# A change to a kernel

A Trainium2 kernel in raw Bass. Each change is traced through the code before it is run; then its result is given, and at the end why.

## The inputs

From the reference program:

~~~python
D_MODEL = 1024
BATCH = 1
SEQ = 512
DEPTH = 1
D_MIX = D_MODEL
D_HG = D_MIX // 2
HG_HEAD_DIM = 128
HG_HEADS = D_HG // HG_HEAD_DIM
D_RG = D_MIX - D_HG
RG_BLOCKS = 8
RG_BLOCK_DIM = D_RG // RG_BLOCKS
RG_CONV_W = 4
RG_CONV_LEFT = RG_CONV_W // 2
RG_C = 8.0
D_FF = 2816
CHUNK = 64
EPS = 1e-6
N_MOD = 9
IN_COLS = 5 * D_HG + 2 * D_RG
kernel_name = "hymba_hgrn2_rglru_macaron_adaln"
~~~

The reference program's inputs, by name, type and shape:

~~~text
x: float32 [1, 512, 1024]
c: float32 [1, 1024]
w_ada: float32 [1, 1024, 9216]
b_ada: float32 [1, 9216]
ffn1_norm: float32 [1, 1024]
ffn1_w1: float32 [1, 1024, 2816]
ffn1_w3: float32 [1, 1024, 2816]
ffn1_w2: float32 [1, 2816, 1024]
mix_norm: float32 [1, 1024]
w_in: float32 [1, 1024, 3584]
hg_lb_fwd: float32 [2, 512]
hg_lb_bwd: float32 [2, 512]
hg_out_norm: float32 [1, 128]
rg_conv_w: float32 [1, 4, 512]
rg_conv_b: float32 [1, 512]
rg_wa_fwd: float32 [1, 8, 64, 64]
rg_ba_fwd: float32 [1, 512]
rg_wx_fwd: float32 [1, 8, 64, 64]
rg_bx_fwd: float32 [1, 512]
rg_lam_fwd: float32 [1, 512]
rg_wa_bwd: float32 [1, 8, 64, 64]
rg_ba_bwd: float32 [1, 512]
rg_wx_bwd: float32 [1, 8, 64, 64]
rg_bx_bwd: float32 [1, 512]
rg_lam_bwd: float32 [1, 512]
w_out: float32 [1, 1024, 1024]
ffn2_norm: float32 [1, 1024]
ffn2_w1: float32 [1, 1024, 2816]
ffn2_w3: float32 [1, 1024, 2816]
ffn2_w2: float32 [1, 2816, 1024]
final_norm: float32 [1024]
~~~

## The kernel

This version passes the check below. Parts that the changes do not touch are left out, as marked.

~~~python
from contextlib import ExitStack
import numpy as np
import concourse.bass as bass
from concourse import mybir
F32 = mybir.dt.float32
F32R = mybir.dt.float32r
U8 = mybir.dt.uint8
ALU = mybir.AluOpType
ACT = mybir.ActivationFunctionType
P = 128
T = 512
D = 1024
FF = 2816
KD = D // P
KF = FF // P
TC = T // P
HEADS = 4
RT = 4
N_MOD = 9
EPS = 1e-6
UNIT = KD * P
# ... lines 22 to 34 left out
EVACS = [sum(w != "v" for w, _ in Z_UNITS[:m + 1]) for m in range(len(Z_UNITS))]
TANH_MIN = -1.0 + 2.0 ** -24
OUT_BLOCKS = ([(k, o) for k in range(6) for o in range(4)] + [(k, o) for k in range(5) for o in (4, 5)]
              + [(k, o) for k in (6, 7) for o in range(4)] + [(k, o) for k in (5, 6, 7) for o in (4, 5)]
# ... lines 39 to 45 stand in the diff
_at = 0
for _name, _n in (("c", 8), ("b_ada", 72), ("norm0", 8), ("norm1", 8), ("norm2", 8), ("norm3", 8),
                  ("lb", 16), ("hg_norm", 1), ("conv_w", 16), ("conv_b", 4), ("ba", 8), ("bx", 8), ("lam", 8)):
# ... lines 49 to 51 left out
def build(nc, xt, wu, wada, vecs_in, bd_in, consts_in, out):
    with ExitStack() as ctx:
        place = [nc.sbuf_base + (-nc.sbuf_base) % 64]
        def at(name, shape, dt, offset):
            n = int(np.prod(shape[1:])) * (1 if dt == U8 else 4)
            return nc.alloc_sbuf_tensor_at(name, shape, dt, offset=offset), offset + (n + 63) // 64 * 64
        def sb(name, shape, dt=F32):
            t, place[0] = at(name, shape, dt, place[0])
            return t
        def sem(name):
            return ctx.enter_context(nc.semaphore(name))
        x = sb("x", [P, KD, T])
        h_at = place[0]
        hhi = sb("hhi", [P, KD, T], F32R)
        hlo = sb("hlo", [P, KD, T], F32R)
        raw = sb("raw", [P, 2, UNIT])
        whi = sb("whi", [P, 2, UNIT], F32R)
        wlo = sb("wlo", [P, 2, UNIT], F32R)
        vecs = sb("vecs", [P, N_VEC])
        ident = sb("ident", [P, P])
# ... lines 72 to 83 stand in the diff
        lbm, omh = small[:, 16:24], small[:, 24:32]
        nomh, omk = small[:, 120:128], small[:, 128:136]
        half_b, half_gain = small[:, 56:72], small[:, 72:73]
        arena = place[0]
        off = arena
        early, off = at("early", [P, BLOCKS, KD, T], F32, off)
        raw2, off = at("raw2", [P, 2, UNIT], F32, off)
        whi2, off = at("whi2", [P, 2, UNIT], F32R, off)
        wlo2, off = at("wlo2", [P, 2, UNIT], F32R, off)
        off = arena
        ghi, off = at("ghi", [P, KF, T], F32R, off)
        glo, off = at("glo", [P, KF, T], F32R, off)
        sq, off = at("sq", [P, 4, T], F32, off)
        silu_sb, off = at("silu_sb", [P, T], F32, off)
# ... lines 98 to 103 stand in the diff
        yhi, _ = at("yhi", [P, KD, T], F32R, h_at)
        ylo, _ = at("ylo", [P, KD, T], F32R, h_at + KD * T * 4)
        off = arena
        vn, off = at("vn", [P, TC, T], F32, off)
        pt, off = at("pt", [P, TC * TC, P], F32, off)
        w3, off = at("w3", [P, 2, 3, T], F32, off)
        cum, off = at("cum", [P, 2, 2, T], F32, off)
        dif, off = at("dif", [P, 2, 2, T], F32, off)
        dec, off = at("dec", [P, 2, 2, T], F32, off)
        qk, off = at("qk", [P, 2, 2, T], F32, off)
        lg, off = at("lg", [P, 2 * 517], F32, off)
        far, off = at("far", [P, 4, P], F32, off)
        tot, off = at("tot", [P, 2, TC], F32, off)
        etot, off = at("etot", [P, 2, 2, TC], F32, off)
        lgend, off = at("lgend", [P, TC], F32, off)
        masks, off = at("masks", [P, 7, P], U8, off)
        resets, off = at("resets", [P, T], F32, off)
        osb, osq = tmp[:, 0, :], tmp[:, 1, :]
        sg, off = at("sg", [P, HEADS, T], F32, off)
        xc, off = at("xc", [P, RT, T], F32, off)
        rxp, off = at("rxp", [P, RT, T + 4], F32, off)
        hr, _ = at("hr", [P, RT, T], F32, off - RT * (T + 4) * 4)
        gg, _ = at("gg", [P, RT, T], F32, off)
        ra, off = at("ra", [P, RT, T], F32, off)
        on, _ = at("on", [P, HEADS, T], F32, off)
        rt, off = at("rt", [P, RT, T], F32, off)
        ri, off = at("ri", [P, RT, T], F32, off)
        mask_f = dif[:].rearrange("p a l t -> p (a l t)")[:, 0:7 * P]
        a2 = tmp
        bd, off = at("bd", [P, 4, RT, P], F32, off)
# ... lines 134 to 142 stand in the diff
            return bank[(6, 6, 0, 6, 7)[n]][:, 0:TC]
        def rb(n):
            return bank[(7, 7, 1, 7, 7)[n]]
# ... lines 146 to 154 stand in the diff
        hi_done, lo_done, unit_used = sem("hi_done"), sem("lo_done"), sem("unit_used")
        ones_set, cs_done, small_done = sem("ones_set"), sem("cs_done"), sem("small_done")
        ada_added, mod_summed, mod_ready = sem("ada_added"), sem("mod_summed"), sem("mod_ready")
# ... lines 158 to 164 stand in the diff
        x_ready, out_ready, stored = sem("x_ready"), sem("out_ready"), sem("stored")
        masks_set = sem("masks_set")
        v_copied, z_evac, rxp_zero = sem("v_copied"), sem("z_evac"), sem("rxp_zero")
        conv_step, xc_ready = sem("conv_step"), sem("xc_ready")
        gates_summed, gate_evac, tanh_done, a_done = sem("gates_summed"), sem("gate_evac"), sem("tanh_done"), sem("a_done")
        a2_done, one_a2, root_done = sem("a2_done"), sem("one_a2"), sem("root_done")
        rg_step, rg_scanned = sem("rg_step"), sem("rg_scanned")
        clamped, k_done, ln_done = sem("clamped"), sem("k_done"), sem("ln_done")
        cum_step, cum_ready, tot_ready, etot_done = sem("cum_step"), sem("cum_ready"), sem("tot_ready"), sem("etot_done")
# ... lines 174 to 180 stand in the diff
            return vecs[:, VEC[name] + i:VEC[name] + i + n]
        def mod(name, i=0, n=1):
            m = MODS.index(name) * KD + i
            return mods[:, m:m + n]
        SHIFT = ("sh1", "sh2", "sh3")
        STEPS = 4 + len(LEVELS)
        STEPS_AT = ([[0], [1, 2]] + [[g + 1] for g in range(2, 10)],
                    [[0, 1], [2], [3, 4], [5, 6], [7], [8, 9], [10]])
        QG_COUNT = {z: 1 + sum(w in "qg" for w, _ in Z_UNITS[:m]) for m, z in enumerate(Z_UNITS) if z[0] in "qg"}
# ... lines 190 to 201 left out
        def _(sp_):
            sp_.dma_start(vecs[:], vecs_in).then_inc(vecs_loaded, 16)
            sp_.dma_start(ident[:], consts_in[:, 0:P]).then_inc(vecs_loaded, 16)
# ... lines 205 to 208 left out
            for q in range(BLOCKS):
                for i in range(4):
                    n = 4 * q + i
                    sp_.dma_start(early[:, q, 2 * i:2 * i + 2, :].rearrange("p k c -> p (k c)"), wada[n]
                                  ).then_inc(first_loaded[n], 16)
# ... lines 214 to 217 left out
            with sp_.Fori(2, N_UNITS // 2) as j:
                for s in range(2):
                    sp_.wait_ge(lo_done, 2 * j + (s - 1))
# ... lines 221 to 227 left out
        def _(pool):
            def add_squares(n, part):
                if part == 0:
                    pool.wait_ge(sq_done, KD * n + 4)
                    nc.gpsimd.tensor_tensor(sq[:, 0:2, :], sq[:, 0:2, :], sq[:, 2:4, :], ALU.add).then_inc(sq_added, 1)
                    pool.wait_ge(sq_added, 4 * n + 1)
                    nc.gpsimd.tensor_tensor(sq[:, 0, :], sq[:, 0, :], sq[:, 1, :], ALU.add).then_inc(sq_added, 1)
                else:
                    pool.wait_ge(sq_done, KD * n + 6)
                    nc.gpsimd.tensor_tensor(sq[:, 0, :], sq[:, 0, :], sq[:, 1, :], ALU.add).then_inc(sq_added, 1)
# ... lines 238 to 259 stand in the diff
                    pool.wait_ge(ada_added, k - 3)
                pool.dma_start(ada[:, k % 4, :], wada[16 + k]).then_inc(ada_loaded[k % 4], 16)
            with pool.Fori(3, N_MOD) as j:
# ... lines 263 to 269 left out
            pool.wait_ge(sq_used, 3 * 2)
# ... lines 271 to 282 left out
            for h in range(HEADS):
# ... lines 284 to 291 left out
                for i, hw in enumerate(LEVELS):
# ... lines 293 to 299 left out
                    nc.gpsimd.tensor_tensor(d5[:, :, :, 0, :], ref, c5[:, :, :, 0, :],
                                            ALU.subtract).then_inc(dif_done, 1)
# ... lines 302 to 310 left out
        def _(act):
            def hi(j, slot):
                act.wait_ge(raw_loaded[slot], 16 if isinstance(j, int) and j == 0 else 16 * j)
                if not (isinstance(j, int) and j == 0):
                    act.wait_ge(unit_used, 2 * j + (slot - 1))
                nc.scalar.activation(whi[:, slot, :], raw[:, slot, :], ACT.Copy).then_inc(hi_done, 1)
            def hi_u(u):
                if u < N_UNITS:
                    hi(u // 2, u % 2)
            def square(n, d):
                act.wait_ge(x_ready, KD * (n - 1) + d + 1)
                act.wait_ge(sq_used, 3 * n + (d >= 4))
                nc.scalar.activation(sq[:, d % 4, :], x[:, d, :], ACT.Square).then_inc(sq_done, 1)
            def root(n):
                act.wait_ge(sq_used, 3 * (n + 1))
                nc.scalar.activation(rms[:], sums(n), ACT.Sqrt, bias=epst[:], scale=1.0 / D).then_inc(rms_done, 1)
            def first_square(d):
                act.wait_ge(x_loaded[d // 2], 16)
                nc.scalar.activation(sq0[:, d, :], x[:, d, :], ACT.Square).then_inc(sq_done, 1)
            def hi_extra(slot):
# ... lines 331 to 350 stand in the diff
                    nc.scalar.activation(hhi[:, d, :], tmp[:, d % 2, :], ACT.Identity,
                                         bias=mod(SHIFT[n], d)).then_inc(hhi_done, 1)
            def hi_second(slot):
                act.wait_ge(raw_loaded[slot], 32)
                act.wait_ge(unit_used, slot + 1)
                nc.scalar.activation(whi[:, slot, :], raw[:, slot, :], ACT.Copy).then_inc(hi_done, 1)
            def up_step(n, f, fp, i):
                j = (U_FFN1, U_FFN2)[n] // 2 + 2 * i + fp
                is_early = isinstance(f, int) and KF * n + f < 2
                if not is_early:
                    hi(j + 1, 0)
# ... lines 362 to 366 left out
                nc.scalar.activation(silu_sb[:], bank[fp], ACT.Silu).then_inc(silu_done, 1)
# ... lines 368 to 372 left out
                nc.scalar.activation(ghi[:, bass.ds(f, 1), :].rearrange("p a t -> p (a t)"), g32[:],
                                     ACT.Copy).then_inc(ghi_done, 1)
# ... lines 375 to 381 left out
            def ffn_down(n):
                norm = (1, 3)[n]
                u0 = (U_FFN1, U_FFN2)[n] + 2 * KF
                if n == 0:
                    act.wait_ge(small_done, 1)
                    nc.scalar.activation(small[:, 32:40], small[:, 32:40], ACT.Exp).then_inc(cs_done, 1)
                    nc.scalar.activation(small[:, 40:56], small[:, 40:56], ACT.Exp).then_inc(cs_done, 1)
                nc.scalar.preload_act_table(ACT.Sqrt)
                for half in range(2):
                    u = u0 + HALF_UNITS * half
                    hi_u(u + 2)
                    if half:
                        for d in range(4):
                            square(norm, d)
                    with act.Fori(0, (PAIR_UNITS if half else HALF_UNITS - 1) // 2) as i:
                        for s in range(2):
                            v = u + 3 + s
                            hi(i + v // 2, v % 2)
                for d in range(4, KD):
                    if d < 7:
                        hi_u(u + PAIR_UNITS + d - 2)
                    square(norm, d)
# ... lines 404 to 424 stand in the diff
            h_upper(1)
            zi = {u: m for m, u in enumerate(Z_UNITS)}
            def z_bank(m):
                act.wait_ge(unit_used, U_MIX + m + 1)
                return bank[m % 2]
            def z_post(m):
                what, i = Z_UNITS[m]
                hi_u(U_MIX + m + 2)
                if what == "v":
                    if i == 3:
                        act.wait_ge(unit_used, U_MIX + m + 1)
                        for c in range(TC):
                            nc.scalar.activation(vn[:, c, :], bank[2 + c], ACT.Copy, scale=0.5).then_inc(v_copied, 1)
                    return
                src = z_bank(m)
                if what == "rx":
                    nc.scalar.activation(rxp[:, i, 2:2 + T], src, ACT.Copy).then_inc(z_evac, 1)
                elif what == "g":
                    nc.scalar.activation(sg[:, i, :], src, ACT.Tanh, scale=0.5).then_inc(z_evac, 1)
                elif what == "gate":
                    act.wait_ge(rg_scanned, RT + i + 1)
                    nc.scalar.activation(gg[:, i, :], src, ACT.Copy).then_inc(z_evac, 1)
                else:
# ... lines 448 to 450 left out
                    slot = {"f": 0, "q": 1, "b": 2}[what]
                    nc.scalar.activation(w3[:, i % 2, slot, :], src, ACT.Tanh, scale=0.5).then_inc(z_evac, 1)
            def logs(h):
                if h:
                    act.wait_ge(cum_ready, 2 * h)
                for lane in range(2):
                    c = 4 * lane + h
                    act.wait_ge(clamped, 2 * h + lane + 1)
                    nc.scalar.activation(lg[:, 517 * lane:517 * lane + T], w3[:, h % 2, 2 * lane, :], ACT.Ln,
                                         bias=lbm[:, c:c + 1], scale=omh[:, c:c + 1]).then_inc(ln_done, 1)
                for lane in range(2):
# ... lines 462 to 464 left out
                    nc.scalar.activation(k, k, ACT.Identity, bias=omk[:, c:c + 1],
                                         scale=nomh[:, c:c + 1]).then_inc(k_done, 1)
            def gate_post(dr, ct):
# ... lines 468 to 471 left out
                nc.scalar.activation(ra[:, ct, :], bank[gate_bank(dr, ct)], ACT.Tanh, bias=half_b[:, gi:gi + 1],
                                     scale=0.5).then_inc(gate_evac, 1)
                nc.scalar.activation(ri[:, ct, :], bank[gate_bank(dr, ct) + 1], ACT.Tanh, bias=half_b[:, 8 + gi:9 + gi],
                                     scale=0.5).then_inc(gate_evac, 1)
                act.wait_ge(gate_evac, 2 * gi + 1)
                nc.scalar.activation(rt[:, ct, :], ra[:, ct, :], ACT.Tanh, bias=sp4[:, gi:gi + 1],
                                     scale=sp4[:, gi:gi + 1]).then_inc(tanh_done, 1)
            def rg_exp(dr, ct):
                gi = RT * dr + ct
                act.wait_ge(tanh_done, gi + 1)
                nc.scalar.activation(ra[:, ct, :], ra[:, ct, :], ACT.Exp, bias=nsp4[:, gi:gi + 1],
                                     scale=nsp4[:, gi:gi + 1]).then_inc(a_done, 1)
# ... lines 484 to 501 left out
            def block_copy(h, s):
# ... lines 503 to 510 left out
                else:
                    p4 = pt[:].rearrange("p (a b) t -> p a b t", a=TC)
                    dst = {1: p4[:, 0:2, 2:4, :], 2: p4[:, 2:4, 0:2, :], 3: pt[:, 0:16:5, :]}[s]
# ... lines 514 to 525 left out
            def o_root(h):
                act.wait_ge(osum_done, h + 1)
                nc.scalar.activation(rms[:], sums(4), ACT.Sqrt, bias=epst[:],
                                     scale=1.0 / P).then_inc(orms_done, 1)
# ... lines 530 to 619 left out
        def _(dve):
            def lo(j, slot):
                dve.wait_ge(hi_done, 2 * j + (slot + 1))
                nc.vector.tensor_tensor(wlo[:, slot, :], raw[:, slot, :], whi[:, slot, :],
                                        ALU.subtract).then_inc(lo_done, 1)
# ... lines 625 to 627 left out
            def ada_add(j, k):
# ... lines 629 to 631 left out
                dst = acc
                if k == 7:
                    dst = fin
# ... lines 635 to 639 left out
                else:
                    nc.vector.scalar_tensor_tensor(dst[:], ada[:, k % 4, :], cs[:, k:k + 1], acc[:], ALU.mult,
                                                   ALU.add).then_inc(ada_added, 1)
            def mod_bias(j):
                dve.wait_ge(mod_summed, j - 1)
                nc.vector.tensor_tensor(mods[:, bass.ds(8 * j, 8)], modp, vecs[:, bass.ds(8 * j + VEC["b_ada"], 8)],
                                        ALU.add).then_inc(mod_ready, 1)
            def add_first_squares(i):
                dve.wait_ge(sq_done, 4 * i + 4)
                a = 4 * i
                nc.vector.tensor_tensor(sq0[:, a:a + 2, :], sq0[:, a:a + 2, :], sq0[:, a + 2:a + 4, :], ALU.add
# ... lines 651 to 673 stand in the diff
                                        of_block(vecs[:, VEC["b_ada"]:VEC["b_ada"] + 2 * KD], q), ALU.add
                                        ).then_inc(block_ready, 1)
                dve.wait_ge(block_ready, 2 * q + 1)
                d = 2 * q
                nc.vector.scalar_tensor_tensor(scale[:, d:d + 2], mod("sc1", d, 2), 1.0, vec("norm0", d, 2), ALU.add,
                                               ALU.mult).then_inc(block_ready, 1)
            def first_tmp(d):
# ... lines 681 to 705 stand in the diff
                for d in range(KD + 1):
                    if d < KD:
                        if d >= 2:
                            dve.wait_ge(hlo_done, KD * n + d - 1)
                        nc.vector.scalar_tensor_tensor(tmp[:, d % 2, :], x[:, d, :], scale[:, KD * n + d:KD * n + d + 1],
                                                       rb(n), ALU.mult, ALU.mult).then_inc(htmp_done, 1)
                    if d:
                        dve.wait_ge(hhi_done, KD * n + d)
                        nc.vector.scalar_tensor_tensor(hlo[:, d - 1, :], tmp[:, (d - 1) % 2, :], mod(SHIFT[n], d - 1),
                                                       hhi[:, d - 1, :], ALU.add, ALU.subtract).then_inc(hlo_done, 1)
            def up_step(n, f, fp, i, mod_j=None):
# ... lines 717 to 727 left out
                nc.vector.tensor_tensor(g32[:], silu_sb[:], bank[2 + fp], ALU.mult).then_inc(gate_prod, 1)
# ... lines 729 to 731 left out
                nc.vector.tensor_tensor(glo[:, bass.ds(f, 1), :].rearrange("p a t -> p (a t)"), g32[:],
                                        ghi[:, bass.ds(f, 1), :].rearrange("p a t -> p (a t)"),
                                        ALU.subtract).then_inc(glo_done, 1)
                for k in ks[2:4]:
                    ada_add(mod_j, k)
            def update(n, d, src):
# ... lines 738 to 742 left out
                nc.vector.scalar_tensor_tensor(x[:, d, :], src, gates[:, KD * n + d:KD * n + d + 1], x[:, d, :],
                                               ALU.mult, ALU.add).then_inc(x_ready, 1)
            def columns(n):
# ... lines 746 to 749 left out
                if sc:
                    nc.vector.scalar_tensor_tensor(scale[:, KD * (n + 1):KD * (n + 2)], mod(sc, 0, KD), 1.0,
                                                   vec(f"norm{n + 1}", 0, KD), ALU.add, ALU.mult).then_inc(cols_ready, 1)
            def ffn_down(n):
# ... lines 754 to 756 left out
                for half in range(2):
                    u = u0 + HALF_UNITS * half
                    lo_u(u + 2)
                    if n == 0 and half == 0:
                        small_values()
                    if half:
                        for d in range(4):
                            update(branch, d, bank[4 + d])
                    with dve.Fori(0, (PAIR_UNITS if half else HALF_UNITS - 1) // 2) as i:
                        for s in range(2):
                            v = u + 3 + s
                            lo(i + v // 2, v % 2)
                for d in range(4, KD):
# ... lines 770 to 779 stand in the diff
                chain[0] += 1
                ins.then_inc(cum_step, 1)
                dve.wait_ge(cum_step, chain[0])
            lam, y_, ym, s_, s2, q_ = (small[:, 8 * i:8 * i + 8] for i in (10, 4, 11, 12, 13, 14))
            lb_e, t8, t9 = small[:, 40:56], small[:, 120:128], small[:, 128:136]
            step(nc.vector.tensor_scalar(lam, vec("lam", 0, 8), -1.0, None, ALU.mult))
            step(nc.vector.tensor_tensor(y_, lam, vec("lam", 0, 8), ALU.min))
            lb0, lb1 = vec("lb", 0, 8), vec("lb", 8, 8)
            step(nc.vector.tensor_tensor(t8, lb0, lb1, ALU.max))
# ... lines 789 to 795 stand in the diff
                step(nc.vector.tensor_tensor(s2, s_, s_, ALU.mult))
                step(nc.vector.tensor_scalar(q_, s2, 1.0 / 17, None, ALU.mult))
                for o in (15, 13, 11, 9, 7, 5, 3):
                    step(nc.vector.scalar_tensor_tensor(q_, q_, 1.0 / o, s2, ALU.add, ALU.mult))
                step(nc.vector.scalar_tensor_tensor(q_, q_, 1.0, s_, ALU.add, ALU.mult))
                step(nc.vector.tensor_scalar(lam, lam, 0.0, None, ALU.max))
                step(nc.vector.scalar_tensor_tensor(q_, q_, 2.0, lam, ALU.mult, ALU.add))
                step(nc.vector.tensor_scalar(nsp4, q_, -4.0, None, ALU.mult))
                step(nc.vector.tensor_scalar(sp4, q_, 4.0, None, ALU.mult))
                step(nc.vector.tensor_scalar(half_b, vec("ba", 0, 16), 0.5, None, ALU.mult))
                step(nc.vector.tensor_scalar(half_gain, vec("hg_norm"), 0.5, None, ALU.mult))
                step(nc.vector.tensor_tensor(t8, lb_e[:, 0:8], lb_e[:, 8:16], ALU.add))
# ... lines 808 to 810 left out
                step(nc.vector.tensor_tensor(t9, lb_e[:, 0:8], lb_e[:, 8:16], ALU.add))
                step(nc.vector.tensor_tensor(t9, t9, lb_e[:, 0:8], ALU.subtract))
                step(nc.vector.tensor_scalar(omh, t9, -0.5, 0.5, ALU.mult, ALU.add))
                step(nc.vector.tensor_tensor(lbm, t9, omh, ALU.add))
# ... lines 815 to 838 stand in the diff
                up_step(0, 2 + fp, fp, 1, 2)
            with dve.Fori(2, 8) as i:
                for fp in range(2):
# ... lines 842 to 890 left out
            def z_post(m):
                what, i = Z_UNITS[m]
                lo_u(U_MIX + m + 2)
                if what in "qg":
                    dst = w3[:, i % 2, 1, :] if what == "q" else sg[:, i, :]
# ... lines 896 to 1004 left out
            for r in range(HEADS):
# ... lines 1006 to 1012 left out
                for g, steps in enumerate(gaps):
# ... lines 1014 to 1019 left out
                        z_post(first + g // 2 - 1)
                    if r == 3 and g in (3, 5):
                        lo_u(U_OUT + g // 2 + 1)
# ... lines 1023 to 1029 stand in the diff
                        one_minus_a2(1, g - 5)
                    if r == 1 and g in (5, 8):
                        recur(1, g // 8)
                    if r == 2 and g in (2, 4):
# ... lines 1034 to 1042 left out
                if r < 3:
                    far_scores(r + 1)
                    z_post(first + 4)
                else:
# ... lines 1047 to 1053 stand in the diff
            columns(1)
            dve.wait_ge(cols_ready, 4)
            for d in range(KD):
# ... lines 1057 to 1063 stand in the diff
                up_step(1, fp, fp, 0)
            with dve.Fori(1, KF // 2) as i:
                for fp in range(2):
                    up_step(1, 2 * i + fp, fp, i)
            ffn_down(1)
            dve.wait_ge(rb_done, 4)
            for d in range(KD):
                nc.vector.scalar_tensor_tensor(outt[:, d, :], x[:, d, :], vec("norm3", d), rb(3), ALU.mult,
                                               ALU.mult).then_inc(out_ready, 1)
        @block.tensor
        def _(pe):
            def three(dst, slot, col, rhi, rlo, start, stop, up=whi, low=wlo):
# ... lines 1076 to 1079 left out
            def up_step(n, f, fp, i):
                j = (U_FFN1, U_FFN2)[n] // 2 + 2 * i + fp
                if isinstance(f, int) and f == 0:
                    for t in range(KD + 2):
                        for s, k in ((0, t), (1, t - 2)):
                            if not 0 <= k < KD:
                                continue
                            if k == 0:
                                pe.wait_ge(lo_done, 2 * j + 1 + s)
                            if s == 0:
                                pe.wait_ge(hlo_done, KD * (0, 2)[n] + k + 1)
# ... lines 1091 to 1119 left out
            def ffn_down(n):
# ... lines 1121 to 1147 left out
                for d in range(4):
                    v = u0 + HALF_UNITS + PAIR_UNITS + d
                    pe.wait_ge(lo_done, v + 1)
# ... lines 1151 to 1154 left out
            def norm_sums(n, part):
                if part == 0 and n:
                    pe.wait_ge(x_ready, KD * (n - 1) + 4)
                if part < 2:
                    pe.wait_ge(sq_added, 4 * n + 2 + 2 * part)
                else:
                    pe.wait_ge(sq_done, KD * n + 8)
                slot = (0, 0, 3)[part]
                for c in range(TC):
                    ins = nc.tensor.matmul(sums(n)[:, c:c + 1], sq[:, slot, c * P:(c + 1) * P], ones[:, 0:1],
                                           start=(part == 0 and c == 0), stop=(part == 2), skip_group_check=True)
                ins.then_inc(sq_used, 1)
            def keep_busy(b, n):
                for _ in range(n):
                    nc.tensor.matmul(bank[b][:, 0:P], ident[:], ones[:], start=True, stop=True)
            def norm_turn(n, b):
                norm_sums(n, 1)
                keep_busy(b, 3)
                norm_sums(n, 2)
                keep_busy(b, 5)
# ... lines 1175 to 1203 stand in the diff
                for c in range(TC):
                    ins = nc.tensor.matmul(sums(0)[:, c:c + 1], sq0[:, 4 * i, c * P:(c + 1) * P], ones[:, 0:1],
                                           start=(i == 0 and c == 0), stop=(i == 1), skip_group_check=True)
                ins.then_inc(sq_used, 1 + i)
            def first_unit(u, ks):
                pe.wait_ge(lo_done, u + 1)
                up, low = ((whi, wlo), (whi2, wlo2))[u // 2]
                for k in ks:
                    pe.wait_ge(hlo_done, k + 1)
                    ins = three(bank[2 * (u % 2) + u // 2], u % 2, k * P, hhi[:, k, :], hlo[:, k, :], k == 0, k == KD - 1,
# ... lines 1214 to 1248 stand in the diff
            for fp in range(2):
                up_step(0, 2 + fp, fp, 1)
            up_step(0, 4, 0, 2)
# ... lines 1252 to 1263 left out
            def z_half(m, part):
                u = U_MIX + m
                what, i = Z_UNITS[m]
                if part == 0:
                    pe.wait_ge(lo_done, u + 1)
                if what == "v":
                    k = 2 * i + part
                    if i == 0:
                        pe.wait_ge(hlo_done, KD + k + 1)
                    elif part == 0:
                        pe.wait_ge(hlo_done, KD + 2 * i + 2)
                    a, b = (w[:, u % 2, part * T:(part + 1) * T] for w in (whi, wlo))
                    for c in range(TC):
                        dst, cc = bank[2 + c], slice(c * P, (c + 1) * P)
# ... lines 1278 to 1306 left out
            def scores(h, s):
# ... lines 1308 to 1312 left out
                dst = bank[4 + (STEPS * h + s) % 2]
# ... lines 1314 to 1332 left out
            def pv(h):
# ... lines 1334 to 1340 left out
                for c in range(TC):
                    ins = nc.tensor.matmul(bank[6], vn[:, c, h * P:(h + 1) * P],
                                           pt[:, 4 * c:4 * c + 4, :].rearrange("p b t -> p (b t)"), start=(c == 0),
                                           stop=(c == TC - 1))
                ins.then_inc(pv_done, 1)
            def o_sums(h):
                pe.wait_ge(osq_done, h + 1)
                if h:
                    pe.wait_ge(on_done, h)
                for c in range(TC):
                    ins = nc.tensor.matmul(sums(4)[:, c:c + 1], osq[:, c * P:(c + 1) * P], ones[:, 0:1], start=True,
# ... lines 1352 to 1360 stand in the diff
                    u = U_OUT + n // 8
                    if n % 8 == 0:
                        pe.wait_ge(lo_done, u + 1)
# ... lines 1364 to 1472 left out
~~~

## The check

Each version is built for the chip and then run in the instruction-level simulator with its race detector on. The run must end, and the outputs must be finite and agree with the reference within bounds. A version can fail by a data race, a semaphore race, a deadlock, NaN or inf, wrong values, a read of memory that it has not written, or a refusal by the build. The simulator fills memory that was never written with NaN and refuses most reads of bytes that still belong to an earlier tile.

## Change 1, to the kernel above

~~~diff
--- before.py
+++ after.py
@@ -39,7 +39,7 @@
               + [(k, o) for o in (6, 7) for k in range(KD)])
 Z_COLUMN = {"q": 0, "f": 512, "b": 1024, "v": 1536, "g": 2048, "rx": 2560, "gate": 3072}
 BLOCKS = 4
-ON_PE = (4, 2, 2, 0)
+COLUMNS = 32
 MODS = ("sc1", "sh1", "g1", "sh2", "sc2", "g2", "sh3", "sc3", "g3")
 MOD_AT = {"sh1": 0, "sc1": 1, "g1": 2, "sh2": 3, "sc2": 4, "g2": 5, "sh3": 6, "sc3": 7, "g3": 8}
 VEC = {}
@@ -72,12 +72,12 @@
         ones = sb("ones", [P, P])
         epst = sb("epst", [P, 1])
         cs = sb("cs", [P, KD])
+        cs32 = sb("cs32", [P, KD, COLUMNS])
         mods = sb("mods", [P, N_MOD * KD])
         scale = sb("scale", [P, 3 * KD])
         gates = sb("gates", [P, 3 * KD])
         rms = sb("rms", [P, TC])
         rinv = sb("rinv", [P, TC])
-        diag = sb("diag", [P, TC, P])
         tmp = sb("tmp", [P, 2, T])
         small = sb("small", [P, 136])
         sp4, nsp4 = small[:, 0:8], small[:, 8:16]
@@ -98,6 +98,7 @@
         g32, off = at("g32", [P, T], F32, off)
         sq0, _ = at("sq0", [P, KD, T], F32, off)
         ada, off = at("ada", [P, 4, D], F32, off)
+        rows, _ = at("rows", [P, 2, T], F32, off)
         acc, off = at("acc", [P, D], F32, off)
         fin, off = at("fin", [P, D], F32, off)
         outt, _ = at("outt", [P, KD, T], F32, arena)
@@ -134,9 +135,8 @@
         psum = ctx.enter_context(nc.psum_tensor("psum", [P, 8, T], F32))
         bank = [psum[:, b, :] for b in range(8)]
         modp = psum[:, 5, 0:8]
-        xr, rbs = sq, g32
         def modq(q):
-            return bank[(5, 4)[q % 2]][:, 0:4]
+            return bank[6][:, 4 + 4 * q:8 + 4 * q]
         def of_block(t, q):
             return t[:, 0:2 * KD].rearrange("p (m d) -> p m d", m=2)[:, :, 2 * q:2 * q + 2]
         def sums(n):
@@ -146,9 +146,8 @@
         vecs_loaded, mix_loaded = sem("vecs_loaded"), sem("mix_loaded")
         x_loaded = [sem(f"x_loaded{i}") for i in range(4)]
         first_loaded = [sem(f"first_loaded{i}") for i in range(4 * BLOCKS)]
-        first_added, block_summed, block_ready, xr_done = (sem("first_added"), sem("block_summed"), sem("block_ready"),
-                                                           sem("xr_done"))
-        rb_copied = sem("rb_copied")
+        rows_done, rows_copied, rows_added = sem("rows_done"), sem("rows_copied"), sem("rows_added")
+        block_summed, block_ready, cs32_zero = sem("block_summed"), sem("block_ready"), sem("cs32_zero")
         extra_loaded = [sem(f"extra_loaded{i}") for i in range(2)]
         ada_loaded = [sem(f"ada_loaded{i}") for i in range(4)]
         raw_loaded = [sem(f"raw_loaded{i}") for i in range(2)]
@@ -158,7 +157,7 @@
         cols_ready = sem("cols_ready")
         sq_done, sq_added, sq_used = sem("sq_done"), sem("sq_added"), sem("sq_used")
         rms_done, rinv_done = sem("rms_done"), sem("rinv_done")
-        diag_done, rb_done, htmp_done = sem("diag_done"), sem("rb_done"), sem("htmp_done")
+        rb_done, htmp_done = sem("rb_done"), sem("htmp_done")
         hhi_done, hlo_done = sem("hhi_done"), sem("hlo_done")
         zq_done, gelu_done = sem("zq_done"), sem("gelu_done")
         silu_done, gate_prod, ghi_done, glo_done = sem("silu_done"), sem("gate_prod"), sem("ghi_done"), sem("glo_done")
@@ -174,7 +173,7 @@
         dif_done, dec_done, qk_done, far_done = sem("dif_done"), sem("dec_done"), sem("qk_done"), sem("far_done")
         scored, blk_copied, blk_masked = sem("scored"), sem("blk_copied"), sem("blk_masked")
         pv_done, osb_done, osq_done, osum_done = sem("pv_done"), sem("osb_done"), sem("osq_done"), sem("osum_done")
-        orms_done, orinv_done, odiag_done, orb_done = sem("orms_done"), sem("orinv_done"), sem("odiag_done"), sem("orb_done")
+        orms_done, orinv_done, orb_done = sem("orms_done"), sem("orinv_done"), sem("orb_done")
         on_step, on_done, yrg_done, yhi_done, y_ready = (sem("on_step"), sem("on_done"), sem("yrg_done"),
                                                          sem("yhi_done"), sem("y_ready"))
         def vec(name, i=0, n=1):
@@ -238,22 +237,7 @@
                     pool.wait_ge(sq_done, KD * n + 7)
                     pool.wait_ge(sq_added, 4 * n + 3)
                     nc.gpsimd.tensor_tensor(sq[:, 0, :], sq[:, 0, :], sq[:, 2, :], ALU.add).then_inc(sq_added, 1)
-            def lower(u, raw, up, low):
-                pool.wait_ge(hi_done, u + 1)
-                nc.gpsimd.tensor_tensor(low[:, u % 2, :], raw[:, u % 2, :], up[:, u % 2, :], ALU.subtract
-                                        ).then_inc(lo_done, 1)
-            def x_rooted(d):
-                nc.gpsimd.tensor_tensor(xr[:, d - 4, :], x[:, d, :], rbs[:], ALU.mult).then_inc(xr_done, 1)
-            for u in range(2):
-                lower(u, raw, whi, wlo)
-            pool.wait_ge(rb_copied, 1)
-            x_rooted(4)
-            x_rooted(5)
-            for u in range(2, 4):
-                lower(u, raw2, whi2, wlo2)
-            x_rooted(6)
-            x_rooted(7)
-            pool.wait_ge(sq_added, 4)
+            pool.wait_ge(sq_used, 3)
             pool.wait_ge(first_loaded[-1], 16)
             for k in range(8):
                 if k >= 4:
@@ -331,20 +315,14 @@
                 act.wait_ge(extra_loaded[slot], 16)
                 nc.scalar.activation(whi2[:, slot, :], raw2[:, slot, :], ACT.Copy).then_inc(hi_done, 1)
             def first_h(d):
-                q = d // 2
-                if d < 4:
-                    act.wait_ge(block_ready, 2 * q + 1)
-                    act.wait_ge(htmp_done, d + 1)
-                    nc.scalar.activation(hhi[:, d, :], tmp[:, d % 2, :], ACT.Identity, bias=mod("sh1", d)
-                                         ).then_inc(hhi_done, 1)
-                else:
-                    act.wait_ge(block_ready, 2 * q + 2)
-                    act.wait_ge(xr_done, d - 3)
-                    nc.scalar.activation(hhi[:, d, :], xr[:, d - 4, :], ACT.Identity, bias=mod("sh1", d),
-                                         scale=scale[:, d:d + 1]).then_inc(hhi_done, 1)
-                    act.wait_ge(hlo_done, d - 1)
-                    nc.scalar.activation(tmp[:, d % 2, :], xr[:, d - 4, :], ACT.Identity, bias=mod("sh1", d),
-                                         scale=scale[:, d:d + 1]).then_inc(htmp_done, 1)
+                act.wait_ge(block_ready, 2 * (d // 2) + 1)
+                act.wait_ge(htmp_done, d + 1)
+                nc.scalar.activation(hhi[:, d, :], tmp[:, d % 2, :], ACT.Identity, bias=mod("sh1", d)).then_inc(hhi_done, 1)
+            def rows_copy(q):
+                act.wait_ge(rows_done, 2 * q + 1)
+                if q >= 2:
+                    act.wait_ge(block_summed, q - 1)
+                nc.scalar.activation(rows[:, q % 2, :], bank[4], ACT.Copy).then_inc(rows_copied, 1)
             def h_upper(n):
                 for d in range(KD):
                     act.wait_ge(htmp_done, KD * n + d + 1)
@@ -404,21 +382,29 @@
                 root(norm)
                 hi_u(u + HALF_UNITS + 1)
             act.wait_ge(vecs_loaded, 32)
+            act.wait_ge(cs32_zero, 1)
+            nc.scalar.activation(cs32[:, :, 0], vec("c", 0, 8), ACT.Silu).then_inc(cs_done, 1)
             nc.scalar.activation(cs[:], vec("c", 0, 8), ACT.Silu).then_inc(cs_done, 1)
             nc.scalar.preload_act_table(ACT.Sqrt)
             for d in range(KD):
                 first_square(d)
             act.wait_ge(ones_set, 2)
+            rows_copy(0)
             root(0)
             hi(0, 0)
+            hi(0, 1)
             first_h(0)
-            hi(0, 1)
             first_h(1)
-            act.wait_ge(htmp_done, 2)
-            nc.scalar.activation(rbs[:], rb(0), ACT.Copy).then_inc(rb_copied, 1)
+            rows_copy(1)
             hi_extra(0)
             hi_extra(1)
-            for d in range(2, KD):
+            for d in range(2, 4):
+                first_h(d)
+            rows_copy(2)
+            for d in range(4, 6):
+                first_h(d)
+            rows_copy(3)
+            for d in range(6, 8):
                 first_h(d)
             ffn_up(0)
             ffn_down(0)
@@ -651,23 +637,10 @@
                                         ).then_inc(sq_added, 1)
                 dve.wait_ge(sq_added, 2 * i + 1)
                 nc.vector.tensor_tensor(sq0[:, a, :], sq0[:, a, :], sq0[:, a + 1, :], ALU.add).then_inc(sq_added, 1)
-            def block_add(q, k):
-                n = sum(KD - ON_PE[i] for i in range(q)) + k - ON_PE[q]
-                half = slice(T * (q % 2), T * (q % 2) + T)
-                dve.wait_ge(first_loaded[4 * q + k // 2], 16)
-                dst = acc[:, half]
-                if k == KD - 1:
-                    dst = fin[:, half]
-                    if q >= 2:
-                        dve.wait_ge(block_summed, q - 1)
-                if k == ON_PE[q]:
-                    if q >= 2:
-                        dve.wait_ge(first_added, n)
-                    nc.vector.tensor_scalar(dst, early[:, q, k, :], cs[:, k:k + 1], None, ALU.mult).then_inc(first_added, 1)
-                else:
-                    dve.wait_ge(first_added, n)
-                    nc.vector.scalar_tensor_tensor(dst, early[:, q, k, :], cs[:, k:k + 1], acc[:, half], ALU.mult,
-                                                   ALU.add).then_inc(first_added, 1)
+            def rows_add(q):
+                dve.wait_ge(rows_done, 2 * q + 2)
+                dve.wait_ge(rows_copied, q + 1)
+                nc.vector.tensor_tensor(rows[:, q % 2, :], rows[:, q % 2, :], bank[5], ALU.add).then_inc(rows_added, 1)
             def block_columns(q):
                 dve.wait_ge(block_summed, q + 1)
                 nc.vector.tensor_tensor(of_block(mods, q), modq(q).rearrange("p (m d) -> p m d", m=2),
@@ -681,25 +654,20 @@
                 dve.wait_ge(block_ready, 2 * (d // 2) + 2)
                 if d >= 2:
                     dve.wait_ge(hlo_done, d - 1)
-                    dve.wait_ge(rb_copied, 1)
                 nc.vector.scalar_tensor_tensor(tmp[:, d % 2, :], x[:, d, :], scale[:, d:d + 1],
-                                               rb(0) if d < 2 else rbs[:], ALU.mult,
+                                               rb(0), ALU.mult,
                                                ALU.mult).then_inc(htmp_done, 1)
             def first_lower(d):
                 dve.wait_ge(hhi_done, d + 1)
-                if d < 4:
-                    nc.vector.scalar_tensor_tensor(hlo[:, d, :], tmp[:, d % 2, :], mod("sh1", d), hhi[:, d, :], ALU.add,
-                                                   ALU.subtract).then_inc(hlo_done, 1)
-                else:
-                    dve.wait_ge(htmp_done, d + 1)
-                    nc.vector.tensor_tensor(hlo[:, d, :], tmp[:, d % 2, :], hhi[:, d, :], ALU.subtract
-                                            ).then_inc(hlo_done, 1)
-            def rms_inverse(n, done, r_done, d_done):
+                nc.vector.scalar_tensor_tensor(hlo[:, d, :], tmp[:, d % 2, :], mod("sh1", d), hhi[:, d, :], ALU.add,
+                                               ALU.subtract).then_inc(hlo_done, 1)
+            def lower_extra(slot):
+                dve.wait_ge(hi_done, 3 + slot)
+                nc.vector.tensor_tensor(wlo2[:, slot, :], raw2[:, slot, :], whi2[:, slot, :], ALU.subtract
+                                        ).then_inc(lo_done, 1)
+            def rms_inverse(n, done, r_done):
                 dve.wait_ge(done, n + 1)
                 nc.vector.reciprocal(rinv[:], rms[:]).then_inc(r_done, 1)
-                dve.wait_ge(r_done, n + 1)
-                nc.vector.tensor_tensor(diag[:], ident[:].unsqueeze(1).broadcast_to([P, TC, P]),
-                                        rinv[:].unsqueeze(2).broadcast_to([P, TC, P]), ALU.mult).then_inc(d_done, 1)
             def h_split(n):
                 dve.wait_ge(rb_done, n + 1)
                 dve.wait_ge(cols_ready, 2 * n)
@@ -770,10 +738,11 @@
                     if d < 7:
                         lo_u(u + PAIR_UNITS + d - 2)
                     update(branch, d, bank[d - 4])
-                rms_inverse((1, 3)[n], rms_done, rinv_done, diag_done)
+                rms_inverse((1, 3)[n], rms_done, rinv_done)
                 lo_u(u + HALF_UNITS + 1)
             nc.vector.memset(ones[:], 1.0).then_inc(ones_set, 1)
             nc.vector.memset(epst[:], EPS).then_inc(ones_set, 1)
+            nc.vector.memset(cs32[:], 0.0).then_inc(cs32_zero, 1)
             dve.wait_ge(vecs_loaded, 32)
             chain = [0]
             def step(ins):
@@ -789,7 +758,7 @@
             step(nc.vector.tensor_tensor(lb_e[:, 0:8], lb0, t8, ALU.subtract))
             nc.vector.tensor_tensor(lb_e[:, 8:16], lb1, t8, ALU.subtract).then_inc(small_done, 1)
             def small_values():
-                dve.wait_ge(cs_done, 3)
+                dve.wait_ge(cs_done, 4)
                 step(nc.vector.tensor_scalar(ym, y_, 2.0, None, ALU.add))
                 step(nc.vector.reciprocal(s_, ym))
                 step(nc.vector.tensor_tensor(s_, s_, y_, ALU.mult))
@@ -815,24 +784,24 @@
                 nc.vector.tensor_scalar(nomh, omh, -1.0, None, ALU.mult)
                 nc.vector.tensor_scalar(omk, lbm, -1.0, 1.0, ALU.mult, ALU.add).then_inc(small_done, 1)
             add_first_squares(0)
-            dve.wait_ge(cs_done, 1)
-            block_add(0, 4)
             add_first_squares(1)
-            for k in range(5, KD):
-                block_add(0, k)
-            rms_inverse(0, rms_done, rinv_done, diag_done)
-            block_columns(0)
-            dve.wait_ge(rb_done, 1)
+            rms_inverse(0, rms_done, rinv_done)
+            rows_add(0)
+            lo(0, 0)
             for q in range(BLOCKS):
-                if q:
-                    for k in range(ON_PE[q], KD):
-                        block_add(q, k)
-                    block_columns(q)
-                if q < 2:
-                    first_tmp(2 * q)
-                    first_tmp(2 * q + 1)
+                block_columns(q)
+                if q == 0:
+                    dve.wait_ge(rb_done, 1)
+                first_tmp(2 * q)
+                first_tmp(2 * q + 1)
                 first_lower(2 * q)
                 first_lower(2 * q + 1)
+                if q == 0:
+                    lo(0, 1)
+                if q < 3:
+                    rows_add(q + 1)
+                if q in (0, 1):
+                    lower_extra(q)
             for fp in range(2):
                 up_step(0, fp, fp, 0)
             for fp in range(2):
@@ -1023,7 +992,7 @@
                     if r < 3 and g == 7:
                         sum_logs(r + 1)
                     if r and g == (6 if r == 3 else 5):
-                        rms_inverse(r - 1, orms_done, orinv_done, odiag_done)
+                        rms_inverse(r - 1, orms_done, orinv_done)
                     if 0 < r < 3 and g == 7:
                         o_norm(r - 1)
                     if r == 0 and 5 <= g < 9:
@@ -1047,7 +1016,7 @@
                     o_norm(2)
                     lo_u(U_OUT + 4)
             y_lower(6)
-            rms_inverse(3, orms_done, orinv_done, odiag_done)
+            rms_inverse(3, orms_done, orinv_done)
             o_norm(3)
             lo_u(U_OUT + 5)
             y_lower(7)
@@ -1057,7 +1026,7 @@
                 if d in (0, 4, 7):
                     lo_u(U_OUT + (6 if d == 0 else 7 if d == 4 else 8))
                 update(1, d, bank[d])
-            rms_inverse(2, rms_done, rinv_done, diag_done)
+            rms_inverse(2, rms_done, rinv_done)
             lo_u(U_OUT + 9)
             h_split(2)
             for fp in range(2):
@@ -1175,29 +1144,35 @@
                 norm_rb(n)
                 if n < 3:
                     keep_busy(b, 11)
+            def spread_roots(dst):
+                for c in range(TC):
+                    ins = nc.tensor.matmul(dst[:, c * P:(c + 1) * P], rinv[:, c:c + 1].broadcast_to([P, P]), ident[:],
+                                           start=True, stop=True)
+                return ins
             def norm_rb(n):
-                pe.wait_ge(diag_done, n + 1)
-                nc.tensor.matmul(rb(n), ones[:], diag[:].rearrange("p c t -> p (c t)"), start=True,
-                                 stop=True).then_inc(rb_done, 1)
+                pe.wait_ge(rinv_done, n + 1)
+                spread_roots(rb(n)).then_inc(rb_done, 1)
             pe.wait_ge(vecs_loaded, 32)
             pe.wait_ge(ones_set, 2)
-            pe.wait_ge(sq_done, 1)
-            def block_direct(q, k):
+            def block_rows(q, r):
                 pe.wait_ge(cs_done, 1)
-                pe.wait_ge(first_loaded[4 * q + k // 2], 16)
-                if q >= 2 and k == 0:
-                    pe.wait_ge(block_ready, 2 * q - 3)
+                if q:
+                    pe.wait_ge((rows_copied, rows_added)[r], q)
+                for g in range(4):
+                    k = 4 * r + g
+                    pe.wait_ge(first_loaded[4 * q + k // 2], 16)
+                    at_ = slice(COLUMNS * g, COLUMNS * g + COLUMNS)
+                    ins = nc.tensor.matmul(bank[4 + r][at_, :], cs32[:, k, :], early[:, q, k, :], start=True, stop=True,
+                                           tile_position=(0, COLUMNS * g))
+                ins.then_inc(rows_done, 1)
+            def block_sums(q):
+                pe.wait_ge(rows_added, q + 1)
+                pe.wait_ge(rms_done, 1)
+                if q:
+                    pe.wait_ge(block_ready, 2 * q - 1)
                 for c in range(4):
-                    nc.tensor.matmul(modq(q)[:, c:c + 1], early[:, q, k, c * P:(c + 1) * P], cs[:, k:k + 1],
-                                     start=(k == 0 and c == 0), stop=False, skip_group_check=True)
-            def block_sums(q):
-                pe.wait_ge(first_added, sum(KD - n for n in ON_PE[:q + 1]))
-                if q >= 2:
-                    pe.wait_ge(block_ready, 2 * q - 3)
-                for c in range(4):
-                    ins = nc.tensor.matmul(modq(q)[:, c:c + 1], fin[:, T * (q % 2) + c * P:T * (q % 2) + (c + 1) * P],
-                                           ones[:, 0:1], start=(ON_PE[q] == 0 and c == 0), stop=(c == 3),
-                                           skip_group_check=True)
+                    ins = nc.tensor.matmul(modq(q)[:, c:c + 1], rows[:, q % 2, c * P:(c + 1) * P], ones[:, 0:1], start=True,
+                                           stop=True)
                 ins.then_inc(block_summed, 1)
             def first_norm_sums(i):
                 pe.wait_ge(sq_added, 2 * i + 2)
@@ -1214,35 +1189,32 @@
                                 up, low)
                 if KD - 1 in ks:
                     ins.then_inc(unit_used, 1)
-            keep_busy(7, 16)
-            block_direct(0, 0)
-            block_direct(0, 1)
+            keep_busy(7, 26)
             first_norm_sums(0)
-            block_direct(0, 2)
-            block_direct(0, 3)
+            keep_busy(7, 2)
+            block_rows(0, 0)
             first_norm_sums(1)
             keep_busy(7, 4)
+            norm_rb(0)
+            block_rows(0, 1)
             block_sums(0)
-            norm_rb(0)
-            keep_busy(4, 10)
+            block_rows(1, 0)
             first_unit(0, range(0, 2))
-            block_direct(1, 0)
-            block_direct(1, 1)
+            block_rows(1, 1)
             first_unit(1, range(0, 2))
             block_sums(1)
-            block_direct(2, 0)
-            block_direct(2, 1)
-            for k in range(2, 4):
-                for u in range(2):
-                    first_unit(u, range(k, k + 1))
+            block_rows(2, 0)
+            first_unit(0, range(2, 4))
+            block_rows(2, 1)
+            first_unit(1, range(2, 4))
+            block_sums(2)
             first_unit(2, range(0, 4))
-            block_sums(2)
-            first_unit(3, range(0, 4))
-            for k in range(4, 6):
-                for u in range(2):
-                    first_unit(u, range(k, k + 1))
+            block_rows(3, 0)
+            block_rows(3, 1)
+            first_unit(3, range(0, 2))
             block_sums(3)
-            for u in range(2, 4):
+            first_unit(3, range(2, 4))
+            for u in range(4):
                 first_unit(u, range(4, 6))
             for u in range(4):
                 first_unit(u, range(6, 8))
@@ -1352,9 +1324,8 @@
                                            stop=True)
                 ins.then_inc(osum_done, 1)
             def o_rb(h):
-                pe.wait_ge(odiag_done, h + 1)
-                nc.tensor.matmul(rb(4), ones[:], diag[:].rearrange("p c t -> p (c t)"), start=True,
-                                 stop=True).then_inc(orb_done, 1)
+                pe.wait_ge(orinv_done, h + 1)
+                spread_roots(rb(4)).then_inc(orb_done, 1)
             def out_blocks(first, behind):
                 for n in range(first, behind):
                     k, o = OUT_BLOCKS[n]
~~~

### Trace

1. The hunks, in order.
 - `ON_PE` goes and `COLUMNS = 32` comes.
 - `cs32` is added and `diag` removed.
 - `rows` is laid at the address of `acc`.
 - `xr` and `rbs` go, and `modq(q)` moves to bank 6, columns 4+4q to 8+4q.
 - Semaphores `rows_done`, `rows_copied`, `rows_added`, `cs32_zero` replace `first_added`, `xr_done`, `rb_copied` and the diag pair.
 - Pool loses `lower` and `x_rooted`, and now waits for `sq_used` 3.
 - ACT gains `rows_copy` and the `cs32` Silu, with a new order.
 - DVE gains `rows_add`, `lower_extra` and the `cs32` memset; `rms_inverse` shrinks; `small_values` waits for `cs_done` 4.
 - PE gains `spread_roots` and `block_rows`; `block_sums` and the issue order change; `o_rb` follows.

2. Space and aliases. `cs32` takes 8·32·4 = 1024 B and `diag` gave up 2048 B, so the arena does not grow. `rows` is 2·512·4 = 4096 B, exactly `acc`. `early`, `raw2`, `whi2`, `wlo2` total 65536+24576 = 90112 B, equal to `ghi`+`glo`, so they stop where `sq` starts. `rows` lies past `sq0`/`ada` (16384 B) and meets neither.

3. Arithmetic of `block_rows`. The memset zeroes all 32 columns, then ACT waits `cs32_zero` 1 and writes column 0. For g = 0..3 the output is `bank[4 + r][32g:32g+32, :]`, K = 128, M = 32, N = 512. Row 32g holds the product for k = 4r+g and the other 31 rows are zero. All 128 partitions of the bank are written, so the copy of a whole bank meets no unwritten byte. `tile_position=(0, 32g)` matches the output's start partition, as the Trainium skill (TensorE: Matmul & The Clock Gate) requires. `rows` is bank 4 plus bank 5, and the ones matmul sums its partitions, giving all eight k. Column c pairs with `of_block` as before.

4. Does the start flag in bank 6 spoil a sum? `sums(0)` accumulates over `first_norm_sums(0)` and `(1)`; between them only banks 7 and 4 are written. `block_sums` comes later, with single finished matmuls. The Trainium skill (PSUM) says a start clears bits, not data, so `sums(0)` and earlier `modq` data stay.

5. Bank conflicts. Bank 6: ACT reads `sums(0)` in `root(0)`, and `block_sums` waits `rms_done` 1. DVE reads `modq(q-1)`, and `block_sums(q)` waits `block_ready` 2q-1, which is the increment on that very read: 1, 3, 5. Bank 4: `block_rows(q,0)` waits `rows_copied` q. Bank 5: `block_rows(q,1)` waits `rows_added` q. Bank 7: after `norm_rb(0)` nothing in the printed opening writes it, and DVE's last `rb(0)` read precedes `hlo_done` 8, which PE needs at k = 7. Units use banks 0, 2, 1, 3. These close.

6. Slots of `rows`. `rows_copy(2)` overwrites slot 0 and waits `block_summed` 1, the read of block 0. `rows_copy(3)` waits 2, the read of block 1. `rows_add(q)` waits both `rows_done` 2q+2 and `rows_copied` q+1. The later `acc` write by `ada_add` follows `block_columns(3)`, which waited `block_summed` 4.

7. Deadlock, opening. ACT's `rows_copy(0)` stands before `root(0)` and needs `rows_done` 1. PE raises it after `first_norm_sums(0)`, which needs DVE's `sq_added` 2 and no root. Then `sq_used` reaches 1+2 = 3, root runs, DVE inverts, and PE does `norm_rb(0)` and `block_rows(0,1)` to `rows_done` 2. DVE's `rows_add(0)` passes, then `lo(0,0)` with `hi_done` 1. `block_sums(0)` passes.

8. Deadlock, q = 1. PE issues `block_rows(1,0)` (count 3) before `first_unit(0, 0..1)`, which needs `lo_done` 1 and `hlo_done` 2. DVE gives the latter in q = 0, with ACT's `first_h(0)`, `(1)` ahead of `rows_copy(1)`. `first_unit(1)` needs `lo_done` 2, from `lo(0,1)` before `rows_add(1)`. `rows_add(1)` needs count 4, issued before that unit. `lower_extra(0)` needs `hi_done` 3, and `hi_extra(0)` follows `rows_copy(1)`.

9. Deadlock, q = 2 and 3. `rows_copy(2)` needs count 5; `block_rows(2,0)` needs `rows_copied` 2 and follows `block_sums(1)`. DVE's `rows_add(2)` needs count 6, behind `first_unit(0, 2..3)` with `hlo_done` 4, already produced. `block_sums(2)` needs `rows_added` 3. `first_unit(2, 0..3)` needs `lo_done` 3. `rows_copy(3)` needs count 7 and follows `first_h(5)`; DVE produces `htmp_done` 6 before `rows_add(3)`. Count 8 needs `rows_added` 3. `first_unit(3)` needs `lo_done` 4 from `lower_extra(1)`. No cycle remains.

10. Removed waits. DVE formerly waited `cs_done` 1 before reading `cs`; now `cs` carries count 2. Its first read is a later `ada_add`, behind `hhi_done` waits on ACT increments issued after the Silu. The skill (TensorE page) gives ScalarE a strict FIFO queue, so this closes. Exps make 3 and 4, matching `cs_done` 4. Pool's `ada` DMA overwrites `sq0`; `sq_used` 3 follows PE's last `sq0` read, and that follows all ACT and DVE accesses. `lo_done` now has one incrementing engine, counts 1 to 4 in order. `htmp_done` still totals 8, all from DVE.

11. `tmp` reuse: `first_tmp(d)` waits `hlo_done` d-1; `first_lower` had waited for ACT's `hhi_done`. Both readers are finished.

12. `spread_roots`. The stationary `rinv[:, c:c+1]` broadcast and `ident` give out[m, n] = `rinv[n, c]`, the old result. Both operands are F32 SBUF, N = 128 each, 2 KiB in all. PE now reads `rinv` directly, so can the next reciprocal overwrite it? It sits where the write of `diag`, also read by PE, sat. `h_split(1)` waits `rb_done` 2 before the heads, and each `o_norm` stands before the next `rms_inverse`. The body of `o_norm` is left out; its consumption of `rb(4)` is unseen. `rms_inverse(2, rms_done…)` comes after `o_norm(3)`, and the last inverse after `h_split(2)`.

13. Forecast: no fault was found. The riskiest new accesses are the column-tiled writes into banks 4 and 5 and the shared bank 6; `pe.wait_ge((rows_copied, rows_added)[r], q)` and `pe.wait_ge(block_ready, 2 * q - 1)` close them. Residual doubt is the builder's view of F32 column tiles and a step-0 stationary operand. A pass is expected.

Verdict before the run: it passes the check (chance of passing: 83 in 100).

### Result

The version passed the check. It also gave the right result on a Trainium2 chip.

## Why change 1 passed

A near version failed with a data race:

~~~text
RaceCondition: Single-core race (core 0)
WRITE(ada_78) without proper synchronization with prior op READ(sq0_77) which is PE instruction #27, but this WRITE is only synchronized with PE instructions through #0. The current op is SDMA packets on SWDGE queue 0 (qPoolDynamic) engines 0,1,2,3,4,5,6,7,8,9,10,11,12,13,14,15 (#0 on engine 0).
Prior Instruction I-2790 :  PE Matmult wait:S[sq_added]>=2 out=[dt.float32@psum_set+3072:[[4096, 128], [1, 1]]] in=[dt.float32@ones_57_set:[[128, 128], [1, 1]], dt.float32@sq0_77_set:[[4096, 128], [1, 128]]] start_tensor_calc=True stop_tensor_calc=False tile_size=(128, 128) tile_position=(0, 0) 
[cut]
~~~

From that version to this one:

~~~diff
--- before.py
+++ after.py
@@ -238,5 +238,5 @@
                     pool.wait_ge(sq_added, 4 * n + 3)
                     nc.gpsimd.tensor_tensor(sq[:, 0, :], sq[:, 0, :], sq[:, 2, :], ALU.add).then_inc(sq_added, 1)
-            pool.wait_ge(sq_added, 4)
+            pool.wait_ge(sq_used, 3)
             pool.wait_ge(first_loaded[-1], 16)
             for k in range(8):
~~~

The weak point is the Pool queue. `sq0` and `ada` are laid at the same offset, 16384 B each, so `pool.dma_start(ada[:, k % 4, :], ...)` overwrites what PE reads in `first_norm_sums`. The line that keeps it right is `pool.wait_ge(sq_used, 3)`: `ins.then_inc(sq_used, 1 + i)` gives 1 + 2 = 3 only after the last matmul over `sq0`.

The near version kept `pool.wait_ge(sq_added, 4)`. That counts DVE's additions, which come before PE's reads. Its message names the pair: WRITE of `ada` against READ of `sq0` by PE instruction #27, a Matmult with wait `sq_added` >= 2. After `keep_busy(7, 26)` that is the first matmul of `first_norm_sums(0)`.

In the kernel before the change the same `sq_added` wait was enough, because Pool had first passed `pool.wait_ge(rb_copied, 1)`. ACT's copy waited `htmp_done` 2, DVE's `first_tmp` stood behind `rb_done` 1, and PE raised that after both sums. The change removes this chain with `x_rooted`. The rule, that a buffer's overwriter must be ordered behind its last reader, is shown by the message; the counts come from the code.

The trace in hindsight. The forecast was right. Step 10 decided it: it named the `ada` DMA over `sq0` and closed it with `sq_used` 3, which follows PE's last read. It did not name the removed `rb_copied` wait as the earlier protection, and step 13 ranked the PSUM writes as riskiest instead. Step 12 rested partly on left-out lines, the body of `o_norm` and the call of `h_split(1)`. The result settles the doubts of step 13: the build and the chip accepted the F32 column tiles and the broadcast stationary `rinv`.

To carry over. When a change removes a block from the queue that later overwrites an aliased buffer, list the waits that go with it and check that a remaining one counts the last reader of the old data, not its last writer.
